# A change to a kernel

A Trainium2 kernel in raw Bass. Each change is traced through the code before it is run; then its result is given, and at the end why.

## The inputs

From the reference program:

~~~python
D_MODEL = 1024
BATCH = 1
SEQ = 512
DEPTH = 1
RWKV_HEAD_DIM = 64
RWKV_HEADS = D_MODEL // (2 * RWKV_HEAD_DIM)
RWKV_WIDTH = RWKV_HEADS * RWKV_HEAD_DIM
DECAY_LORA = 64
ICLR_LORA = 64
GATE_LORA = 128
GN_EPS = 64e-5
N_DIR = 2
DA_HEAD_DIM = 64
DA_HEADS = D_MODEL // (4 * DA_HEAD_DIM)
DA_V_DIM = 2 * DA_HEAD_DIM
DA_QK_WIDTH = DA_HEADS * 2 * DA_HEAD_DIM
DA_V_WIDTH = DA_HEADS * DA_V_DIM
SUBLN_EPS = 1e-5
Q_BLOCK = 128
ROPE_THETA = 500000.0
ROPE_DIM = DA_HEAD_DIM // 4
D_FF = 4 * D_MODEL
PLE_DIM = 256
N_BRANCH = 2
RMS_EPS = 1e-6
RWKV_COLS = 3 * RWKV_WIDTH + N_DIR * DECAY_LORA + N_DIR * ICLR_LORA + GATE_LORA
DA_COLS = 2 * DA_QK_WIDTH + DA_V_WIDTH
GATE_COLS = N_BRANCH * D_MODEL
IN_COLS = RWKV_COLS + DA_COLS + GATE_COLS
CTX_LEN = 256
GRID_W = 64
RET_HEADS = 4
RET_DK = 128
RET_DV = 128
RET_CHUNK = 128
RET_W = RET_HEADS * RET_DV
RET_SCALE = RET_DK ** -0.5
ATT_HEADS = 8
ATT_KV_HEADS = 2
ATT_GROUP = ATT_HEADS // ATT_KV_HEADS
ATT_HD = 64
EPS = 1e-6
def setup_inputs(seed=0):
    out = dict(first_inputs(seed))
    for name, value in second_inputs(seed + 1).items():
        if name != "x":
            out[name + "_2"] = value
    return out
def setup_inputs(seed=0):
    import zlib
    import numpy as np
    out = dict(_drawn_inputs(seed))
    spreads = {}
    factors = {'rwkv_w2': 8.0,
     'rwkv_a2': 7.043,
     'rwkv_k_k': 4.258,
     'rwkv_k_a': 3.56,
     'rwkv_ln_w': 4.355,
     'rwkv_ln_b': 8.0,
     'da_lk1': 5.232,
     'da_lq2': 5.833,
     'da_lk2': 8.0,
     'da_subln_w': 2.758,
     'norm_ple': 8.0,
     'c_ctx_2': 3.975,
     'norm1_g_2': 8.0,
     'norm2_g_2': 22.745,
     'ret_gn_g_2': 8.0,
     'q_norm_g_2': 8.0,
     'k_norm_g_2': 8.0,
     'final_norm_g_2': 7.596}
    for name, (base, spread) in spreads.items():
        noise = np.random.default_rng([zlib.crc32(name.encode()), seed]).standard_normal(out[name].shape)
        drawn = base * np.exp(spread * noise) if base else spread * noise
        out[name] = jnp.asarray(drawn.astype(out[name].dtype))
    for name, factor in factors.items():
        out[name] = (out[name] * factor).astype(out[name].dtype)
    return out
~~~

## The kernel

This version passes the check below. Parts that the changes do not touch are left out, as marked.

~~~python
from contextlib import ExitStack
import numpy as np
import concourse.bass as bass
from concourse import mybir
F32 = mybir.dt.float32
F32R = mybir.dt.float32r
ALU = mybir.AluOpType
ACT = mybir.ActivationFunctionType
AX_X = mybir.AxisListType.X
P = 128
D = 1024
T = 512
TC = 256
KT = D // P
# ... lines 15 to 17 left out
CH = 64
NCH = T // CH
R_TILES = 15
DA_HEADS = 4
FF_GROUPS = 4
# ... lines 23 to 31 left out
KEYS = TC + T
# ... lines 33 to 67 left out
    before = [lambda row, col: row < col, lambda row, col: row > col]
    parts = [before[d](i[:, None] % 64, t64).astype(f) for d in range(2)]
# ... lines 70 to 121 left out
RAW_SLOTS = 4
SPLIT_SLOTS = 3
AHEAD = 2
UNITS_AHEAD = 5
MOD_PARTS = 6
# ... lines 127 to 129 left out
class Job:
    def __init__(self, weight, moving, width=T, unit=None, bank=None):
        self.weight, self.moving, self.width, self.unit, self.bank = weight, moving, width, unit, bank
        self.key = weight if unit is None else (weight, unit)
        self.kt = TILES[weight][2] if unit is None else len(moving)
class Program:
    def __init__(self, nc, ctx, dram):
        self.nc, self.ctx, self.dram = nc, ctx, dram
        self.pair = [ctx.enter_context(nc.psum_tensor(f"pair{i}", [P, 1024], F32)) for i in range(4)]
        self.bank = [self.pair[i // 2][:, 512 * (i % 2):512 * (i % 2) + 512] for i in range(8)]
# ... lines 140 to 144 left out
        self.job_done = self.sem("job_done")
# ... lines 146 to 149 left out
        self.taken = 0
        self.jobs = 0
# ... lines 152 to 158 left out
    def sem(self, name):
        return self.ctx.enter_context(self.nc.semaphore(name))
# ... lines 161 to 165 left out
    def stage_sems_kept(self, prefix, names):
        return {k: self.sem(prefix + k) for k in names}
# ... lines 168 to 174 stand in the diff
                size *= n
            here = at[0]
            at[0] += -(-size // 32) * 32
# ... lines 178 to 183 left out
        for job in jobs:
# ... lines 185 to 199 left out
    def slot_free(self, key):
        n = 1 if key in self.units else 2
        before = [self.half_at[key] + i - 2 * SPLIT_SLOTS for i in range(n)]
        return max([self.last_job[self.half_user[h]] for h in before if h >= 0], default=0)
    def slot(self, key):
        at = self.half_at[key] % (2 * SPLIT_SLOTS)
# ... lines 206 to 229 left out
class Stage:
    jobs = ()
# ... lines 232 to 235 left out
    def before(self, pe, n):
        pass
# ... lines 238 to 243 left out
    def act(self, act, n, bank, done):
        pass
    def dve(self, dve, n, bank, done):
        pass
    def pool(self, pool):
        pass
    def late(self, n):
# ... lines 251 to 253 left out
def gemm_block(pr, hi, lo, stages, first_ahead=(), pe_after=nothing, act_after=nothing, dve_after=nothing, sp_after=nothing,
               sp_between=nothing, between=0, behind=nothing, split_before=0, first_bank=0, sp_first=nothing, pe_first=nothing, pool_first=nothing, act_first=nothing, dve_first=nothing):
    nc = pr.nc
    order = [(stage, n) for stage in stages for n in range(len(stage.jobs))]
    pr.plan([stage.jobs[n] for stage, n in order])
    first, first_split, splits, end = pr.first_job, pr.first_split, len(pr.seq) - pr.first_split, pr.taken
    behind()
    batches, at = [], 0
# ... lines 262 to 367 left out
        self.pr, self.Q, self.out_hi, self.out_lo = pr, Q, out_hi, out_lo
# ... lines 369 to 372 left out
        self.probT, self.oT, self.small, self.lam = (
            scratch("da_" + k, shape) for k, shape in (("probT", [P, TB, T]), ("oT", [P, 4, T]), ("small", [P, 2, 8]), ("lam", [P, 8])))
# ... lines 375 to 403 left out
        pr, nc, s, Q = self.pr, self.pr.nc, self.s, self.Q
# ... lines 405 to 455 left out
        pr, nc, s = self.pr, self.pr.nc, self.s
# ... lines 457 to 499 left out
        pr, nc, s, Q, small = self.pr, self.pr.nc, self.s, self.Q, self.small
# ... lines 501 to 527 left out
        pr, nc, s = self.pr, self.pr.nc, self.s
# ... lines 529 to 553 left out
    def __init__(self, pr, jobs, Q, beside, norm, x_in, consts_in, rstd, start_loads):
        self.pr, self.jobs, self.Q, self.beside, self.norm, self.x_in, self.consts_in, self.rstd = (
            pr, jobs, Q, beside, norm, x_in, consts_in, rstd)
        self.start_loads = start_loads
# ... lines 558 to 608 left out
class Shift(Stage):
    def __init__(self, pr, jobs, U, pad, beside, spill, rstd, gates, activations):
        self.pr, self.jobs, self.U, self.pad, self.beside, self.spill, self.rstd = pr, jobs, U, pad, beside, spill, rstd
        self.gates, self.activations = gates, activations
        self.scaled, self.own, self.added, self.zeroed = (pr.opening("shift_" + k) for k in ("scaled", "own", "added", "zeroed"))
# ... lines 614 to 618 left out
        pr, nc = self.pr, self.pr.nc
# ... lines 620 to 628 left out
    def add(self, dve, n):
        pr, nc, pad, t = self.pr, self.pr.nc, self.pad, RWKV_ORDER[n]
        U = self.U(t)
# ... lines 632 to 656 left out
    def __init__(self, pr, x, x_hi=None, x_lo=None, gain=None):
        self.pr, self.x, self.gain, self.x_hi, self.x_lo = pr, x, gain, x_hi, x_lo
        self.use, self.split = pr.sum_uses, pr.sum_splits
        pr.sum_uses += 1
        pr.sum_splits += gain is not None
    def act(self, act, k):
        if self.gain is not None:
            self.act_hi(act, k)
        self.act_square(act, k)
# ... lines 666 to 668 left out
        pr, nc, u = self.pr, self.pr.nc, self.use
# ... lines 670 to 674 left out
    def dve(self, dve, k):
        if self.gain is not None:
            dve.wait_ge(self.pr.sum_hi, KT * self.split + k + 1)
            self.pr.nc.vector.scalar_tensor_tensor(self.x_lo[:, k, :], self.x[:, k, :], self.gain(k),
                                                   self.x_hi[:, k, :].bitcast(F32), ALU.mult, ALU.subtract)\
                .then_inc(self.pr.sum_lo, 1)
    def dve_add(self, dve, k):
        pr = self.pr
# ... lines 683 to 685 left out
        one = pr.sum_sq[:, 0, :] if k == 1 else pr.sum_acc[:, :]
        pr.nc.vector.tensor_tensor(pr.sum_acc[:, :], one, pr.sum_sq[:, k % 2, :], ALU.add).then_inc(pr.sum_added, 1)
    def pool(self, pool):
        pr, nc, u = self.pr, self.pr.nc, self.use
# ... lines 690 to 701 left out
        pr, nc, u = self.pr, self.pr.nc, self.use
# ... lines 703 to 707 left out
        pr, nc, u = self.pr, self.pr.nc, self.use
# ... lines 709 to 711 left out
        pr, nc, u = self.pr, self.pr.nc, self.use
        act.wait_ge(pr.sum_done, u + 1)
        nc.scalar.activation(rstd, pr.bank[7], ACT.Ln, scale=1.0 / D, bias=pr.eps(0)).then_inc(pr.sum_log, 1)
    def finish_exp(self, act, rstd):
        pr, nc, u = self.pr, self.pr.nc, self.use
        act.wait_ge(pr.sum_log, u + 1)
        nc.scalar.activation(rstd, rstd, ACT.Exp, scale=-0.5).then_inc(pr.sum_rstd, 1)
# ... lines 719 to 728 left out
        self.pr, self.x, self.rstd, self.out_gain, self.first = pr, x, rstd, out_gain, first
# ... lines 730 to 743 left out
        pr, nc = self.pr, self.pr.nc
        k, half = self.steps[i]
# ... lines 746 to 757 left out
        pr, nc, cols = self.pr, self.pr.nc, self.cols(half)
# ... lines 759 to 763 left out
        pr, nc = self.pr, self.pr.nc
# ... lines 765 to 773 left out
        pr, nc, cols = self.pr, self.pr.nc, self.cols(half)
# ... lines 775 to 779 left out
    def dve(self, dve, i):
        for k in self.SCALES.get(self.steps[i], ()):
            self.scale(dve, k, 0)
# ... lines 783 to 788 left out
    def __init__(self, pr, x, hi, lo, gain, shift):
        super().__init__(pr, x, hi, lo, gain)
        self.shift = shift
        self.shift_hi, self.shift_lo = pr.sem("shift_hi"), pr.sem("shift_lo")
# ... lines 793 to 795 left out
        pr, nc, u = self.pr, self.pr.nc, self.use
# ... lines 797 to 799 left out
        x, hi, _ = self.parts(k)
        nc.scalar.activation(hi, x, ACT.Copy, scale=self.gain(k)).then_inc(pr.sum_hi, 1)
# ... lines 802 to 806 left out
        pr, nc = self.pr, self.pr.nc
# ... lines 808 to 813 left out
        x, hi, lo = self.parts(k)
        nc.vector.scalar_tensor_tensor(lo, x, self.gain(k), hi.bitcast(F32), ALU.mult, ALU.subtract).then_inc(pr.sum_lo, 1)
class SplitBefore:
    def __init__(self, pr, hi, lo):
        self.pr, self.w, self.s = pr, pr.taken, len(pr.seq)
        cols, slot = slice(0, TILES[self.w][2] * P), pr.halves // 2 % SPLIT_SLOTS
        self.raw, self.hi, self.lo = pr.raw[:, self.w % RAW_SLOTS, cols], hi[:, slot, cols], lo[:, slot, cols]
    def high(self, act):
        act.wait_ge(*self.pr.landed(self.w))
        self.pr.nc.scalar.copy(self.hi, self.raw).then_inc(self.pr.hi_made, 1)
    def low(self, dve):
        dve.wait_ge(self.pr.hi_made, self.s + 1)
        self.pr.nc.vector.tensor_tensor(self.lo, self.raw, self.hi.bitcast(F32), ALU.subtract).then_inc(self.pr.lo_made, 1)
# ... lines 827 to 835 left out
        self.pr, self.first, self.parts, self.rstd, self.w_hi, self.staged, self.spill = pr, first, parts, rstd, w_hi, staged, spill
        self.hi_made, self.lo_made, self.out, self.stored = (pr.sem("gate_" + k) for k in ("hi", "lo", "out", "stored"))
        self.back = [pr.sem(f"gate_back{i}") for i in range(2)]
        self.tiles, self.point_of, taken = [], {}, 0
# ... lines 840 to 848 left out
        at, pair = self.point_of[j] + 3, self.point_of[j] + 3 - self.start_of_pairs
# ... lines 850 to 861 left out
        pr, nc = self.pr, self.pr.nc
        for at in self.tiles[point]:
# ... lines 864 to 876 left out
    def high(self, act, j):
        pr = self.pr
        act.wait_ge(*pr.landed(self.first + j))
        if j >= 2:
            act.wait_ge(pr.job_done, pr.last_job[self.first + j - 2])
        pr.nc.scalar.copy(self.w_hi[:, j % 2, :], self.weight(j)).then_inc(self.hi_made, 1)
    def low(self, dve, j):
        dve.wait_ge(self.hi_made, j + 1)
        self.pr.nc.vector.tensor_tensor(self.weight_low(j), self.weight(j), self.w_hi[:, j % 2, :].bitcast(F32), ALU.subtract).then_inc(self.lo_made, 1)
    def act(self, act, point):
        pr = self.pr
        for j in range(self.JOBS):
            if self.point_of[j] + 2 == point and j + 2 < self.JOBS:
                self.high(act, j + 2)
    def dve(self, dve, point):
        pr = self.pr
# ... lines 893 to 911 left out
def rwkv_block(pr, U, w_lora, room, spare, gates, back, room_free, earlier, first_weight):
    nc, c = pr.nc, pr.c
    with ExitStack() as ctx:
# ... lines 915 to 941 left out
        TURNED = ((0, "Kt"), (0, "Bh"), (0, "Kh"), (1, "Bh"), (1, "Kh"), (1, "Kt"))
# ... lines 943 to 965 left out
        ORDER = [list(range(NCH)), list(range(NCH))[::-1]]
# ... lines 967 to 1590 left out
        self.pr, self.A, self.B, self.out_hi, self.out_lo = pr, A, B, out_hi, out_lo
# ... lines 1592 to 1596 left out
        self.small, self.qgain = room("at_small", [P, 4, 4]), spare[1]("at_qgain", [P, 1])
# ... lines 1598 to 1606 left out
        self.turned_at, self.added_at = {2: (3,), 4: (4,)}, {1: (2,), 3: (3,), 6: (4,)}
# ... lines 1608 to 1634 left out
        pr, nc, c, s = self.pr, self.pr.nc, self.pr.c, self.s
# ... lines 1636 to 1650 left out
        pr, nc, s = self.pr, self.pr.nc, self.s
# ... lines 1652 to 1663 left out
    def dve(self, dve, h, point):
        pr, nc, s = self.pr, self.pr.nc, self.s
        if (h, point) == (0, 1):
            nc.vector.tensor_scalar(self.qgain[:, :], pr.param("q_norm")(0), ATT_SCALE, None, ALU.mult).then_inc(s["qgain"], 1)
        self.dve_turned(dve, self.turned_in.get((h, point), ()))
        self.dve_added(dve, self.added_in.get((h, point), ()))
    def dve_normed(self, dve, items):
        pr, nc, s = self.pr, self.pr.nc, self.s
# ... lines 1672 to 1694 left out
        pr, nc, s = self.pr, self.pr.nc, self.s
# ... lines 1696 to 1705 left out
        pr, nc, c, s = self.pr, self.pr.nc, self.pr.c, self.s
# ... lines 1707 to 1743 left out
        pr, nc, c, s = self.pr, self.pr.nc, self.pr.c, self.s
# ... lines 1745 to 1779 left out
        pr, nc, c, s = self.pr, self.pr.nc, self.pr.c, self.s
# ... lines 1781 to 1826 left out
        self.pr, self.V = pr, V
# ... lines 1828 to 1867 left out
        for half in range(2):
# ... lines 1869 to 1918 left out
        S = t("scores", [P, 2, TB, T])
        state = t("state", [P, 2, P])
        rstd = decays.turned
# ... lines 1922 to 2085 left out
                    nc.vector.tensor_tensor(out_lo[:, j, :], o[:, j % 2, :], out_hi[:, j, :].bitcast(F32), ALU.subtract).then_inc(s["lo"], 1)
# ... lines 2087 to 2139 left out
    def __init__(self, pr, U, u_gate, g2, rstd, y_hi, y_lo):
        self.pr, self.U, self.u_gate, self.g2, self.rstd, self.y_hi, self.y_lo = pr, U, u_gate, g2, rstd, y_hi, y_lo
        self.first_out, self.summed, self.normed = (pr.passing("ro_" + k) for k in ("first_out", "summed", "normed"))
        (self.landed, self.sg, self.sq, self.var, self.log, self.rstd_made, self.g, self.y, self.hi, self.lo) = (
            pr.passing("ro_" + k) for k in ("in", "sg", "sq", "var", "log", "rstd", "g", "y", "hi", "lo"))
# ... lines 2145 to 2148 left out
        pr, nc, U = self.pr, self.pr.nc, self.U
# ... lines 2150 to 2168 left out
        pr, nc, U = self.pr, self.pr.nc, self.U
# ... lines 2170 to 2189 left out
        pr, nc, U = self.pr, self.pr.nc, self.U
# ... lines 2191 to 2209 left out
    def __init__(self, pr, jobs, G, gates, o_back, beside, load):
        self.pr, self.jobs, self.G, self.gates, self.o_back, self.beside, self.load = pr, jobs, G, gates, o_back, beside, load
        self.sigmoid, self.scaled = pr.passing("merge_sig"), pr.passing("merge_da")
    def before(self, pe, n):
        self.beside.pe(pe, n)
        if n == 0:
            pe.wait_ge(self.o_back, 32)
        if n == 2:
            pe.wait_ge(self.beside.first_out, 1)
        if n == 3:
            pe.wait_ge(self.beside.summed, 1)
# ... lines 2221 to 2231 left out
    def dve(self, dve, n, bank, done):
        self.beside.dve(dve, n)
        dve.wait_ge(self.pr.job_done, done)
        dve.wait_ge(self.sigmoid, n + 1)
        self.pr.nc.vector.tensor_tensor(self.G[:, 8 + n, :], bank, self.G[:, 8 + n, :], ALU.mult).then_inc(self.scaled, 1)
# ... lines 2237 to 2244 left out
    def __init__(self, pr, jobs, G, da, m_hi, m_lo):
        self.pr, self.jobs, self.G, self.da, self.m_hi, self.m_lo = pr, jobs, G, da, m_hi, m_lo
        self.scaled, self.summed, self.hi, self.lo = (pr.passing("merge_" + k) for k in ("rwkv", "sum", "hi", "lo"))
# ... lines 2248 to 2252 left out
    def act(self, act, n, bank, done):
        if n == 0:
            act.wait_ge(self.da.gates.back[0], 16)
            for tile in range(8):
                self.pr.nc.scalar.activation(self.G[:, tile, :], self.G[:, tile, :], ACT.Sigmoid).then_inc(self.da.sigmoid, 1)
        act.wait_ge(self.summed, n + 1)
        self.pr.nc.scalar.copy(self.m_hi[:, n, :], self.G[:, 8 + n, :]).then_inc(self.hi, 1)
    def low(self, dve, n):
        dve.wait_ge(self.hi, n + 1)
        self.pr.nc.vector.tensor_tensor(self.m_lo[:, n, :], self.G[:, 8 + n, :], self.m_hi[:, n, :].bitcast(F32), ALU.subtract)\
            .then_inc(self.lo, 1)
# ... lines 2264 to 2279 left out
    def __init__(self, pr, name, x, moving, norm, gate=None, x_in=None, ready_sem=None):
        self.pr, self.x, self.norm, self.gate, self.x_in, self.ready_sem = pr, x, norm, gate, x_in, ready_sem
        self.jobs = [Job(pr.taken + n, moving) for n in range(KT)]
        self.added = pr.sem(name + "_out")
# ... lines 2284 to 2288 left out
    def act(self, act, n, bank, done):
        if n == KT - 1:
            self.pr.nc.scalar.preload_act_table(ACT.Ln)
        act.wait_ge(self.added, n + 1)
        self.norm.act(act, n)
# ... lines 2294 to 2307 left out
    def __init__(self, *args, last_step, parts_ready, **kwargs):
        super().__init__(*args, **kwargs)
        self.last_step, self.parts_ready = last_step, parts_ready
# ... lines 2311 to 2321 left out
class Modulation:
    def __init__(self, pr, cc, spread, room):
# ... lines 2324 to 2367 left out
    def reduce(self, pe, combo):
# ... lines 2369 to 2371 left out
        at = MOD_PARTS * KT * row + KT * part
# ... lines 2373 to 2377 left out
    def finish(self, dve):
# ... lines 2379 to 2389 left out
        nc.vector.tensor_tensor(pr.gains[:, 3, :], pr.gains[:, 0, :], pr.param_cols("norm_final"), ALU.mult).then_inc(self.made, 1)
# ... lines 2391 to 2393 left out
        nc.vector.tensor_scalar_add(pr.gains[:, 4, :], pr.gains[:, 4, :], RMS_EPS).then_inc(self.made, 1)
# ... lines 2395 to 2410 stand in the diff
    def bank(self, name):
        col = TC * int(name[1])
        return self.pr.bank[4 + "wxyz".index(name[0])][:, col:col + TC]
    def job(self, w, Q, i):
        pr = self.pr
        source, moving, bank = self.UNITS[i]
        if i == 0:
            self.pairs.append(w)
        first, second = pr.raw[:, w % RAW_SLOTS, :], pr.raw[:, (w + 1) % RAW_SLOTS, :]
        raw = {"a11": (first[:, 0:512], pr.landed(w)), "a12": (first[:, 512:1024], pr.landed(w)), "a22": (second[:, 512:1024], pr.landed(w + 1)),
               "s1": (self.sums[0], (self.summed, 4 * Q + 1)), "s2": (self.sums[1], (self.summed, 4 * Q + 2)),
# ... lines 2422 to 2434 stand in the diff
        if Q == 0 and self.UNITS[i][1] in self.turned_ready:
# ... lines 2436 to 2449 stand in the diff
            part = self.parts(Q)[:, t, :]
            self.pr.nc.scalar.activation(part, part, ACT.Relu).then_inc(self.positive, 1)
        for t in range(2):
            part = self.parts(Q)[:, t, :]
# ... lines 2454 to 2474 stand in the diff
            dve.wait_ge(self.joined, 4 * Q + 1)
            nc.vector.tensor_tensor(c[:, 2, :], bank, c[:, 1, :], ALU.add).then_inc(self.joined, 1)
        if i == self.SPREAD:
            dve.wait_ge(self.joined, 4 * Q + 2)
            nc.vector.tensor_tensor(c[:, 1:4:2, :], bank.unsqueeze(1).to_broadcast([P, 2, TC]), c[:, 1:3, :], ALU.add).then_inc(self.joined, 1)
        if i == self.LAST:
            dve.wait_ge(self.joined, 4 * Q + 3)
# ... lines 2482 to 2489 stand in the diff
        pr, nc, w = self.pr, self.pr.nc, self.pairs[Q]
        s1, s2, s4 = self.sums
        first, second = pr.raw[:, w % RAW_SLOTS, :], pr.raw[:, (w + 1) % RAW_SLOTS, :]
        a11, a12, a21, a22 = first[:, 0:512], first[:, 512:1024], second[:, 0:512], second[:, 512:1024]
        source = [source for source, _, _ in self.UNITS]
        def split(name):
            if Q:
                pool.wait_ge(pr.lo_made, pr.split_no[self.pairs[Q - 1], source.index(name)])
# ... lines 2498 to 2500 left out
        nc.gpsimd.tensor_tensor(s1, a21, a22, ALU.add).then_inc(self.summed, 1)
        pool.wait_ge(self.summed, 4 * Q + 1)
        split("s2")
        nc.gpsimd.tensor_tensor(s2, s1, a11, ALU.subtract).then_inc(self.summed, 1)
        nc.gpsimd.tensor_tensor(a21, a11, a21, ALU.subtract).then_inc(self.summed, 1)
        pool.wait_ge(self.summed, 4 * Q + 2)
# ... lines 2507 to 2513 stand in the diff
    halved = 0
    paired = None
    def __init__(self, pr, name, x, moving, f_hi, f_lo, relu, sq, norm, gate=None, modulation=None, mod_from=None, of=None, beside=None):
        self.beside, self.early = beside, nothing
        self.pr, self.x, self.f_hi, self.f_lo, self.relu, self.sq = pr, x, f_hi, f_lo, relu, sq
        self.norm, self.gate, self.modulation, self.mod_from, self.of = norm, gate, modulation, mod_from, of
# ... lines 2520 to 2528 stand in the diff
            order[-3:] = [("down", FF_GROUPS - 1, j, half) for half in range(2) for j in range(KT - 3, KT)]
        weights = [(kind, g, j) for kind, g in ff_order() for j in range(8)]
        self.ups = [sum(k == "up" and half != 0 for k, _, _, half in order[:n]) for n in range(len(order) + 1)]
        self.downs = [sum(k == "down" for k, _, _, _ in order[:n]) for n in range(len(order) + 1)]
        self.jobs = [None if kind == "pair" else Job(pr.taken + weights.index((kind, g, j)), moving if kind == "up" else
                         [(f_hi[:, g % 2, k, self.cols(half)], f_lo[:, g % 2, k, self.cols(half)]) for k in range(KT)],
                         T if half is None else TC) for n, (kind, g, j, half) in enumerate(order)]
# ... lines 2536 to 2542 stand in the diff
            for part, row in modulation.combos:
                step = modulation.steps.index((part, KT - 1, row))
                n = min(m for m in range(len(order)) if len(modulation.steps) * (m + 1) // modulation.spread > step)
                self.due.append(n + 4)
    def cols(self, half):
        return slice(0, T) if half is None else slice(TC * half, TC * half + TC)
# ... lines 2549 to 2555 stand in the diff
            self.of.pe(pe)
        for combo, m in enumerate(self.due):
# ... lines 2558 to 2564 left out
    def act(self, act, n, bank, done):
        nc = self.pr.nc
        kind, g, j, half = self.order[n]
# ... lines 2568 to 2570 left out
                self.of.finish(act, self.pr.rstd[:, 0, :])
        if kind == "up":
# ... lines 2573 to 2584 stand in the diff
            if j == KT - 1:
                nc.scalar.preload_act_table(ACT.Ln)
# ... lines 2587 to 2589 left out
                self.beside.act(act, j)
    def dve(self, dve, n, bank, done):
# ... lines 2592 to 2602 stand in the diff
                self.modulation.begin(dve)
            if self.of is not None:
                self.of.rstd_ready(dve)
        if kind == "up":
            u = self.ups[n]
            if u >= 2:
                dve.wait_ge(self.sq_made, u - 1)
# ... lines 2610 to 2639 left out
    def low(self, dve, u, g, j):
        dve.wait_ge(self.hi, u + 1)
        self.pr.nc.vector.tensor_tensor(self.f_lo[:, g % 2, j, :], self.sq[:, u % 2, :], self.f_hi[:, g % 2, j, :].bitcast(F32), ALU.subtract)\
            .then_inc(self.lo, 1)
# ... lines 2644 to 2657 left out
class ContextNorm:
    def __init__(self, pr, x, sq, rstd, hi, lo):
        self.pr, self.x, self.sq, self.rstd, self.hi, self.lo = pr, x, sq, rstd, hi, lo
        (self.landed, self.squared, self.added, self.summed, self.log, self.rstd_made, self.y_made, self.hi_made, self.lo_made) = (
            pr.sem("ctx_" + k) for k in ("in", "sq", "acc", "sum", "log", "rstd", "y", "hi", "lo"))
# ... lines 2663 to 2665 left out
    def act(self, act, j):
        if j in (4, 5):
            act.wait_ge(self.landed, 16)
            half = slice(4 * (j - 4), 4 * (j - 3))
            self.pr.nc.scalar.activation(self.sq[:, half, :], self.x[:, half, :], ACT.Square).then_inc(self.squared, 1)
    def dve(self, dve):
        dve.wait_ge(self.squared, 2)
        for i, half in enumerate((4, 2, 1)):
            if i:
                dve.wait_ge(self.added, i)
            self.pr.nc.vector.tensor_tensor(self.sq[:, 0:half, :], self.sq[:, 0:half, :], self.sq[:, half:2 * half, :], ALU.add)\
                .then_inc(self.added, 1)
# ... lines 2678 to 2700 left out
    def __init__(self, pr, x, moving, of, modulation, p_raw, p_hi, p_lo, sig, context, acc2):
        self.pr, self.x, self.of, self.modulation, self.context = pr, x, of, modulation, context
        self.p_raw, self.p_hi, self.p_lo, self.sig, self.acc2 = p_raw, p_hi, p_lo, sig, acc2
        self.jobs = [Job(pr.taken + n, moving if n % 2 == 0 else split_parts(p_hi, p_lo, 2)) for n in range(2 * KT)]
        (self.p_in, self.p_hi_made, self.p_lo_made, self.gate, self.sigmoid, self.mul, self.added, self.sq, self.acc2_made) = (
            pr.sem("ple_" + k) for k in ("in", "hi", "lo", "gate", "sig", "mul", "add", "sq", "acc2"))
    def load(self, pool):
        pool.dma_start(self.p_raw[:, :, :], self.pr.dram["p"].rearrange("(k p) t -> p k t", p=P)).then_inc(self.p_in, 16)
    def before(self, pe, n):
        pr, nc = self.pr, self.pr.nc
        if n == 1:
            pe.wait_ge(self.p_lo_made, 1)
            self.of.pe(pe)
            self.context.pe(pe)
# ... lines 2715 to 2789 left out
class SecondIn(Stage):
# ... lines 2791 to 2810 left out
    def before(self, pe, n):
# ... lines 2812 to 2852 left out
    def dve(self, dve, n, bank, done):
        pr, nc = self.pr, self.pr.nc
        if n == 0:
            dve.wait_ge(self.made, 1)
            for k in range(KT + 1):
                if k < KT:
                    if k >= 4:
                        dve.wait_ge(self.lo, k - 3)
                    nc.vector.scalar_tensor_tensor(self.y[:, k % 4, :], self.x[:, k, :], pr.gains[:, 3, k:k + 1], self.factor[:, 0, :],
                                                   ALU.mult, ALU.mult).then_inc(self.y_made, 1)
                if k:
                    dve.wait_ge(self.hi, k)
                    nc.vector.scalar_tensor_tensor(self.a_lo[:, k - 1, :], self.y[:, (k - 1) % 4, :], pr.mod[:, 0, k - 1:k],
                                                   self.a_hi[:, k - 1, :].bitcast(F32), ALU.add, ALU.subtract).then_inc(self.lo, 1)
        k = n - self.SQUARES
        if 1 <= k < KT:
# ... lines 2869 to 2871 left out
            one = pr.sum_sq[:, 0, :] if k == 1 else pr.sum_acc[:, :]
            nc.vector.tensor_tensor(pr.sum_acc[:, :], one, pr.sum_sq[:, k % 2, :], ALU.add).then_inc(self.sq_added, 1)
# ... lines 2874 to 2881 left out
class SecondUp(FeedForward):
    RAW = 3
# ... lines 2884 to 2890 stand in the diff
        (self.turned_raw, self.turned_shift, self.turned_high, self.turned_low) = (
# ... lines 2892 to 2898 stand in the diff
        self.x_hi, self.x_lo, self.y, self.sum_before, self.shifted = x_hi, x_lo, y, before_sum, shifted
        self.y_made, self.y_hi, self.y_lo, self.half_out, self.shift_out, self.shift_in = (
            pr.sem(f"{name}_{k}") for k in ("y", "y_hi", "y_lo", "half", "shift", "shift_in"))
        for n in range(2 * self.RAW):
# ... lines 2903 to 2943 stand in the diff
        return [[n] for n in range(first)] + [[first, first + 1]] + [[n] for n in range(first + 2, len(self.jobs))]
    def before(self, pe, n):
# ... lines 2946 to 2963 left out
    def act(self, act, n, bank, done):
        pr, nc = self.pr, self.pr.nc
        if n == 0:
            self.first_done = done
# ... lines 2968 to 2977 stand in the diff
            act.wait_ge(self.shift_out, u + 1)
            nc.scalar.activation(self.relu[:, u % 2, :], self.relu[:, u % 2, :], ACT.Relu, bias=self.shifted[:, u:u + 1]).then_inc(self.shift_in, 1)
# ... lines 2980 to 2983 left out
    def dve(self, dve, n, bank, done):
        pr, nc = self.pr, self.pr.nc
        if n == 0:
# ... lines 2987 to 2997 stand in the diff
            nc.vector.tensor_tensor(self.shift_step, half[:, 4:8], half[:, 0:4], ALU.subtract).then_inc(self.turned_shift, 1)
# ... lines 2999 to 3007 stand in the diff
        if u >= 2:
            dve.wait_ge(self.sq_made, u - 1)
        if half == 0:
            nc.vector.tensor_copy(self.shifted[:, u:u + 1], bank[:, TC:TC + 1]).then_inc(self.shift_out, 1)
# ... lines 3012 to 3015 left out
def bass_two_blocks(nc, dram, out):
    with ExitStack() as ctx:
# ... lines 3018 to 3031 left out
        pr.mod = pr.tile("mod", [P, 2, 48])
        pr.gains = pr.tile("gains", [P, 5, 8])
# ... lines 3034 to 3038 left out
        pr.sum_sq, pair = pr.tile("norm_sq", [P, 2, T]), pr.tile("norm_pair", [P, 2, T])
        pr.sum_acc, pr.rstd = pair[:, 0, :], pair[:, 1:2, :]
        pr.room_start = -(-(SBUF_END - nc.sbuf_bytes_remaining) // 32) * 32
        U = pr.tile("rwkv_in", [P, R_TILES - 1, T], F32, ctx, side="right")
# ... lines 3043 to 3052 left out
        with ExitStack() as in_scope:
# ... lines 3054 to 3116 left out
            shift = Shift(pr, [Job(pr.taken + 12 + n, h_parts) for n in range(R_TILES)], lambda n: U[:, n, :] if n < R_TILES - 1 else u_gate[:, :], pad, attention, spill, norm_rstd[:, :], gates, activations)
            gemm_block(pr, hi, lo, [da_in, shift], first_ahead=(0, 0, 1), pe_first=warm_up, act_first=table_first, dve_first=derive, pe_after=first_gate, act_after=lambda act: gates.high(act, 1),
                       dve_after=lambda dve: gates.low(dve, 1), sp_after=landed, behind=gates.plan)
        G = pr.room(0, 32)("gates", [P, 2 * KT, T])
# ... lines 3121 to 3152 left out
        f_hi, f_lo = room("ff1_f_hi", [P, 2, KT, T], F32R), room("ff1_f_lo", [P, 2, KT, T], F32R)
# ... lines 3154 to 3164 left out
        A, B = room("att_in", [P, 6, T]), room("att_ctx", [P, 2, TC])
        room = pr.room(86, 128)
        V, W = room("ret_in", [P, 16, T]), room("ret_ctx", [P, 8, TC])
# ... lines 3168 to 3182 left out
        a_hi, a_lo = h_hi, h_lo
# ... lines 3184 to 3188 left out
        norm2 = GainedSum(pr, x, raw_hi, raw_lo, lambda k: pr.gains[:, 2, k:k + 1], pr.mod[:, 0, 24:32])
        norm_out = HalvedSum(pr, "out", x, pr.rstd[:, 0, :], pr.param("final2"), (pr.sum_done, norm2.use + 1))
        out2 = SecondOut(pr, "out2", x, split_parts(a_hi, a_lo, KT), norm2, gate=lambda n: pr.mod[:, 0, 16 + n:17 + n],
                         last_step=last_step, parts_ready=parts_ready)
        pr.taken += KT
# ... lines 3194 to 3207 stand in the diff
            for k in range(KT):
                norm_out.scale(dve, k, 1)
        def store(sp):
            for half in range(2):
                cols = norm_out.cols(half)
                for k in range(0, KT, 2):
# ... lines 3214 to 3220 stand in the diff
        assert pr.taken == len(TILES) == pr.streamed
def columns(v):
# ... lines 3223 to 3228 left out
def lay_out(inputs):
# ... lines 3230 to 3234 left out
    out2 = np.r_[0:512, 512 + heads]
# ... lines 3236 to 3266 left out
def kernel(**inputs):
# ... lines 3268 to 3271 left out
    dram = {k: nc.dram_tensor(f"in_{k}", v.shape, F32, kind="ExternalInput").ap() for k, v in arrays.items()}
# ... lines 3273 to 3276 left out
~~~

## The check

Each version is built for the chip and then run in the instruction-level simulator with its race detector on. The run must end, and the outputs must be finite and agree with the reference within bounds. A version can fail by a data race, a semaphore race, a deadlock, NaN or inf, wrong values, a read of memory that it has not written, or a refusal by the build. The simulator fills memory that was never written with NaN and refuses most reads of bytes that still belong to an earlier tile. The race detector takes semaphore waits and drains, with what follows from them, as order. Queue order serves between TensorE's matmuls and transposes, except in the row-tile case below; on another engine it does not order a compute instruction's write after an earlier compute instruction's read, whatever the distance. It also counts as data races, when nothing orders them, two engines on one PSUM bank and 32-partition quadrant, reads included; two matmuls from different row tiles of one tiling mode into one bank and quadrant; and two Pool instructions in which different Q7 cores both read or both write the same 16 partitions, the cores being counted from each operand's start partition. A wait on an engine's compute instruction covers its earlier compute instructions. Most reads of SBUF or PSUM bytes last written under another tensor's name are refused, padding included.

## Change 1, to the kernel above

~~~diff
--- before.py
+++ after.py
@@ -168,7 +168,7 @@
     def tile(self, name, shape, dtype=F32, ctx=None, side=None):
         return (ctx or self.ctx).enter_context(self.nc.sbuf_tensor(name, shape, dtype, side=side))
     def room(self, start, end):
-        at = [self.room_start + 1024 * start]
+        at = [self.room_start + int(1024 * start)]
         def tile(name, shape, dtype=F32):
             size = 4
             for n in shape[1:]:
@@ -2395,16 +2395,17 @@
     def ready(self, engine):
         engine.wait_ge(self.made, 9)
 class PairedUps:
-    UNITS = (("a11", "b11", "w0"), ("s2", "t2", "x1"), ("a12", "b21", "x0"), ("s3", "t3", "w1"), ("s1", "t1", "y0"), ("s4", "b22", "z0"), ("a22", "t4", "z1"))
+    UNITS = (("a11", "b11", "y0"), ("s2", "t2", "x1"), ("a12", "b21", "x0"), ("s3", "t3", "w0"), ("s1", "t1", "y1"), ("s4", "b22", "z0"), ("a22", "t4", "z1"))
     FIRST, JOIN, NEXT, SPREAD, LAST = 0, 2, 3, 4, 6
-    def __init__(self, pr, name, parts, turned_hi, turned_lo, sums, copy, turned_ready):
+    def __init__(self, pr, name, first, parts, turned_hi, turned_lo, sums, copy, turned_ready):
+        self.first = first
         self.pr, self.sums, self.copy, self.turned_ready = pr, sums, copy, turned_ready
         x_hi, x_lo = parts
-        first, second = slice(0, TC), slice(TC, T)
+        early, late = slice(0, TC), slice(TC, T)
         quarter = lambda k, cols: [(x_hi[:, k + i, cols], x_lo[:, k + i, cols]) for i in range(KT // 2)]
-        self.moving = {"b11": quarter(0, first), "b21": quarter(KT // 2, first), "b22": quarter(KT // 2, second)}
+        self.moving = {"b11": quarter(0, early), "b21": quarter(KT // 2, early), "b22": quarter(KT // 2, late)}
         for t in range(4):
-            self.moving[f"t{t + 1}"] = [(turned_hi[:, t, i, :], turned_lo[:, t, i, :]) for i in range(KT // 2)]
+            self.moving[f"t{t + 1}"] = [(turned_hi[t][:, i, :], turned_lo[t][:, i, :]) for i in range(KT // 2)]
         self.pairs = []
         self.summed, self.copied, self.joined, self.positive, self.squared = (
             pr.sem(f"{name}_{k}") for k in ("w_sum", "copied", "joined", "positive", "squared"))
@@ -2422,13 +2423,17 @@
                "s3": (second[:, 0:512], (self.summed, 4 * Q + 3)), "s4": (self.sums[2], (self.summed, 4 * Q + 4))}
         pr.units[w, i] = raw[source]
         return Job(w, self.moving[moving], TC, unit=i, bank=self.bank(bank))
+    def number(self, g, q):
+        return 4 * (g - self.first) + q
+    def group(self, Q):
+        return Q // 4 + self.first
     def parts(self, Q):
         return (self.ff.relu, self.ff.sq)[Q % 2]
     def quarters(self, Q):
         return self.parts(Q).rearrange("p a (b t) -> p (a b) t", b=2)
     def before(self, pe, Q, i):
         bank = self.UNITS[i][2]
-        if bank == "w1":
+        if bank == "y1":
             pe.wait_ge(self.copied, Q + 1)
         elif Q and bank in ("w0", "x1", "y0", "z0"):
             pe.wait_ge(self.joined, 4 * (Q - 1) + {"w0": 2, "x1": 1, "y0": 3, "z0": 4}[bank])
@@ -2436,14 +2441,14 @@
             pe.wait_ge(*self.turned_ready[self.UNITS[i][1]])
     def act(self, act, Q, i, bank, done):
         if i == self.FIRST:
-            if Q % 4:
-                self.positives(act, Q - 1)
             if Q:
                 act.wait_ge(self.joined, 4 * (Q - 1) + 1)
             act.wait_ge(self.pr.job_done, done)
             self.pr.nc.scalar.copy(self.copy, bank).then_inc(self.copied, 1)
-        if i in (2, 3) and Q % 4:
-            self.high(act, Q - 1, i - 2)
+        if i == 1 and Q % 4:
+            self.positives(act, Q - 1)
+        if i in (3, 4) and Q % 4:
+            self.high(act, Q - 1, i - 3)
     def positives(self, act, Q):
         act.wait_ge(self.joined, 4 * Q + 4)
         for t in range(2):
@@ -2454,21 +2459,21 @@
             act.wait_ge(self.positive, 2 * Q + 1 + t)
             self.pr.nc.scalar.activation(part, part, ACT.Square).then_inc(self.squared, 1)
     def high(self, act, Q, t):
-        ff, g = self.ff, Q // 4 + 1
+        ff, g = self.ff, self.group(Q)
         act.wait_ge(self.squared, 2 * Q + 1 + t)
         if g >= 2:
             act.wait_ge(self.pr.job_done, ff.first_done + ff.last_down[g - 2])
         self.pr.nc.scalar.copy(ff.f_hi[:, g % 2, 2 * (Q % 4) + t, :], self.parts(Q)[:, t, :]).then_inc(ff.hi, 1)
     def dve(self, dve, Q, i, bank, done):
         nc, ff = self.pr.nc, self.ff
-        if i in (3, 4) and Q % 4:
-            self.low(dve, Q - 1, i - 3)
+        if i in (4, 5) and Q % 4:
+            self.low(dve, Q - 1, i - 4)
         dve.wait_ge(self.pr.job_done, done)
         c = self.quarters(Q)
         if i == self.JOIN:
             dve.wait_ge(self.copied, Q + 1)
             if Q < 2:
-                dve.wait_ge(ff.sq_made if Q == 0 else ff.lo, KT)
+                dve.wait_ge(ff.sq_made if Q == 0 else ff.lo, KT * self.first)
             both = self.pr.bank[5].rearrange("p (b t) -> p b t", b=2)
             nc.vector.tensor_tensor(c[:, 0:2, :], both, self.copy.unsqueeze(1).to_broadcast([P, 2, TC]), ALU.add).then_inc(self.joined, 1)
         if i == self.NEXT:
@@ -2482,8 +2487,8 @@
             both = self.pr.bank[7].rearrange("p (b t) -> p b t", b=2)
             nc.vector.tensor_tensor(c[:, 1:3, :], both, c[:, 1:3, :], ALU.add).then_inc(self.joined, 1)
     def low(self, dve, Q, t):
-        ff, g = self.ff, Q // 4 + 1
-        dve.wait_ge(ff.hi, KT + 2 * Q + t + 1)
+        ff, g = self.ff, self.group(Q)
+        dve.wait_ge(ff.hi, KT * self.first + 2 * Q + t + 1)
         self.pr.nc.vector.tensor_tensor(ff.f_lo[:, g % 2, 2 * (Q % 4) + t, :], self.parts(Q)[:, t, :],
                                         ff.f_hi[:, g % 2, 2 * (Q % 4) + t, :].bitcast(F32), ALU.subtract).then_inc(ff.lo, 1)
     def weights(self, pool, Q):
@@ -2507,7 +2512,6 @@
         split("s4")
         nc.gpsimd.tensor_tensor(s4, a12, s2, ALU.subtract).then_inc(self.summed, 1)
     def pool(self, pool):
-        self.ff.pool_turned(pool)
         for Q in range(len(self.pairs)):
             self.weights(pool, Q)
 class FeedForward(Stage):
@@ -2520,9 +2524,9 @@
         self.relu_made, self.sq_made, self.hi, self.lo, self.added = (pr.sem(f"{name}_{k}") for k in ("relu", "sq", "hi", "lo", "added"))
         order = self.order = [(kind, g, j, half) for i, (kind, g) in enumerate(ff_order()) for j in range(8)
                               for half in ((0, 1) if i == 0 and j < self.halved else (None,))
-                              if not (self.paired and kind == "up" and g)]
+                              if not (self.paired and kind == "up" and g >= self.paired.first)]
         if self.paired:
-            for g in range(1, FF_GROUPS):
+            for g in range(self.paired.first, FF_GROUPS):
                 at = min(n for n, (kind, gg, _, _) in enumerate(order) if kind == "down" and gg == g - 1)
                 order[at:at] = [("pair", g, q, i) for q in range(KT // 2) for i in range(len(self.paired.UNITS))]
         if self.halved:
@@ -2536,7 +2540,7 @@
         if self.paired:
             for n, (kind, g, q, i) in enumerate(order):
                 if kind == "pair":
-                    self.jobs[n] = self.paired.job(pr.taken + weights.index(("up", g, 2 * q)), 4 * (g - 1) + q, i)
+                    self.jobs[n] = self.paired.job(pr.taken + weights.index(("up", g, 2 * q)), self.paired.number(g, q), i)
         self.last_down = {g: max(n for n, (k, gg, _, _) in enumerate(order) if k == "down" and gg == g) for g in range(FF_GROUPS)}
         self.due = []
         if modulation is not None:
@@ -2549,7 +2553,7 @@
     def before(self, pe, n):
         kind, g, j, i = self.order[n]
         if kind == "pair":
-            self.paired.before(pe, 4 * (g - 1) + j, i)
+            self.paired.before(pe, self.paired.number(g, j), i)
         if kind == "down" and j == 0:
             pe.wait_ge(self.lo, 8 * (g + 1))
         if n == 1 and self.of is not None:
@@ -2573,12 +2577,12 @@
             act.wait_ge(self.relu_made, self.ups[n] + 1)
             self.square(act, self.ups[n], g, j)
         elif kind == "pair":
-            self.paired.act(act, 4 * (g - 1) + j, half, bank, done)
-        elif self.paired and g < FF_GROUPS - 1 and j < 2:
+            self.paired.act(act, self.paired.number(g, j), half, bank, done)
+        elif self.paired and self.paired.first <= g + 1 < FF_GROUPS and j < 2:
             if j == 0:
-                self.paired.positives(act, 4 * g + 3)
+                self.paired.positives(act, self.paired.number(g + 1, 3))
             for t in range(2 * j):
-                self.paired.high(act, 4 * g + 3, t)
+                self.paired.high(act, self.paired.number(g + 1, 3), t)
         elif g == FF_GROUPS - 1 and self.halved:
             self.norm.act(act, n - len(self.order) + len(self.norm.steps), self.added, self.downs[n] + 1)
         elif g == FF_GROUPS - 1:
@@ -2592,11 +2596,11 @@
         nc, x = self.pr.nc, self.x
         kind, g, j, half = self.order[n]
         if kind == "pair":
-            self.paired.dve(dve, 4 * (g - 1) + j, half, bank, done)
+            self.paired.dve(dve, self.paired.number(g, j), half, bank, done)
             return
-        if self.paired and kind == "down" and g < FF_GROUPS - 1 and j == 1:
+        if self.paired and kind == "down" and self.paired.first <= g + 1 < FF_GROUPS and j == 1:
             for t in range(2):
-                self.paired.low(dve, 4 * g + 3, t)
+                self.paired.low(dve, self.paired.number(g + 1, 3), t)
         dve.wait_ge(self.pr.job_done, done)
         if n == 0:
             if self.modulation is not None:
@@ -2884,7 +2888,7 @@
     SCALED = {2: (0, 1, 2), 3: (3,), 4: (4, 5, 6, 7)}
     SQUARED = {2: 0, 4: 1, 6: 2}
     LOW = {3: 0, 4: 1, 6: 2}
-    TURNED = {8: (0, 1), 9: (2,), 10: (3,)}
+    TURNED = 2
     def __init__(self, pr, name, x, x_hi, x_lo, y, before_sum, shifted, differences, shift_step, paired, *args, **kwargs):
         self.halved = self.RAW
         self.differences, self.shift_step = differences, shift_step
@@ -2892,7 +2896,7 @@
             pr.sem(f"{name}_turned_{k}") for k in ("raw", "shift", "hi", "lo"))
         self.turned_hi, self.turned_lo, sums, copy = paired
         low = lambda n: (self.turned_low, n)
-        self.paired = PairedUps(pr, name, (x_hi, x_lo), self.turned_hi, self.turned_lo, sums, copy,
+        self.paired = PairedUps(pr, name, 2, (x_hi, x_lo), self.turned_hi, self.turned_lo, sums, copy,
                                 {"t1": low(1), "t2": low(5), "t3": low(9), "t4": low(10)})
         self.paired.ff = self
         super().__init__(pr, name, x, split_parts(x_hi, x_lo, KT), *args, **kwargs)
@@ -2903,41 +2907,43 @@
             half, width = self.order[n][3], TC + (2 if n % 2 == 0 else 0)
             self.jobs[n] = Job(self.jobs[n].weight, [(before_sum.x_hi[:, k, half, 0:width], before_sum.x_lo[:, k, half, 0:width])
                                                      for k in range(KT)], width)
-    def pool_turned(self, pool):
-        nc, y, t, h = self.pr.nc, self.y, self.differences, KT // 2
-        first, second = slice(0, TC), slice(TC, T)
-        pool.wait_ge(self.y_made, KT)
-        pool.wait_ge(self.pr.job_done, self.first_job_done + 2 * self.RAW - 1)
-        nc.gpsimd.tensor_tensor(t[:, 0, :, :], y[:, 0:h, second], y[:, 0:h, first], ALU.subtract).then_inc(self.turned_raw, 1)
-        pool.wait_ge(self.turned_raw, 1)
-        nc.gpsimd.tensor_tensor(t[:, 1, :, :], y[:, h:KT, second], t[:, 0, :, :], ALU.subtract).then_inc(self.turned_raw, 1)
-        nc.gpsimd.tensor_tensor(t[:, 2, :, :], y[:, h:KT, second], y[:, 0:h, second], ALU.subtract).then_inc(self.turned_raw, 1)
-        pool.wait_ge(self.turned_raw, 2)
-        nc.gpsimd.tensor_tensor(t[:, 3, :, :], y[:, h:KT, first], t[:, 1, :, :], ALU.subtract).then_inc(self.turned_raw, 1)
+    def turned_at(self, n):
+        kind, g, j, _ = self.order[n]
+        return j if (kind, g) == ("down", self.paired.first - 2) and j < self.TURNED + 4 else None
+    def difference(self, dve, t):
+        nc, y, d, h = self.pr.nc, self.y, self.differences, KT // 2
+        early, late = slice(0, TC), slice(TC, T)
+        one, other = ((y[0][:, :, late], y[0][:, :, early]), (y[1][:, :, late], d[0][:, :, :]), (y[1][:, :, late], y[0][:, :, late]),
+                      (y[1][:, :, early], d[1][:, :, :]))[t]
+        if t in (1, 3):
+            dve.wait_ge(self.turned_raw, t)
+        if t == 0:
+            dve.wait_ge(self.y_made, KT)
+        nc.vector.tensor_tensor(d[t][:, :, :], one, other, ALU.subtract).then_inc(self.turned_raw, 1)
     def turned_shifts(self, t):
         return {1: self.pr.mod[:, 0, 28:32], 2: self.shift_step}.get(t)
     def turned_act(self, act, t):
         nc, shift = self.pr.nc, self.turned_shifts(t)
         act.wait_ge(self.turned_raw, t + 1)
         if shift is None:
-            nc.scalar.copy(self.turned_hi[:, t, :, :], self.differences[:, t, :, :]).then_inc(self.turned_high, 1)
+            nc.scalar.copy(self.turned_hi[t][:, :, :], self.differences[t][:, :, :]).then_inc(self.turned_high, 1)
             return
         act.wait_ge(self.turned_shift, 1)
         for i in range(KT // 2):
-            nc.scalar.activation(self.turned_hi[:, t, i, :], self.differences[:, t, i, :], ACT.Identity, bias=shift[:, i:i + 1])\
+            nc.scalar.activation(self.turned_hi[t][:, i, :], self.differences[t][:, i, :], ACT.Identity, bias=shift[:, i:i + 1])\
                 .then_inc(self.turned_high, 1)
     def turned_dve(self, dve, t):
-        nc, shift, hi = self.pr.nc, self.turned_shifts(t), self.turned_hi.bitcast(F32)
+        nc, shift, hi = self.pr.nc, self.turned_shifts(t), self.turned_hi[t][:, :, :].bitcast(F32)
         made = (0, 1, 5, 9)[t]
         if shift is None:
             dve.wait_ge(self.turned_high, made + 1)
-            nc.vector.tensor_tensor(self.turned_lo[:, t, :, :], self.differences[:, t, :, :], hi[:, t, :, :], ALU.subtract)\
+            nc.vector.tensor_tensor(self.turned_lo[t][:, :, :], self.differences[t][:, :, :], hi, ALU.subtract)\
                 .then_inc(self.turned_low, 1)
             return
         dve.wait_ge(self.turned_shift, 1)
         for i in range(KT // 2):
             dve.wait_ge(self.turned_high, made + i + 1)
-            nc.vector.scalar_tensor_tensor(self.turned_lo[:, t, i, :], self.differences[:, t, i, :], shift[:, i:i + 1], hi[:, t, i, :],
+            nc.vector.scalar_tensor_tensor(self.turned_lo[t][:, i, :], self.differences[t][:, i, :], shift[:, i:i + 1], hi[:, i, :],
                                            ALU.add, ALU.subtract).then_inc(self.turned_low, 1)
     def batches(self):
         first = 2 * self.RAW
@@ -2968,10 +2974,11 @@
             self.sum_before.finish(act, pr.rstd[:, 0, :])
         for k in self.SCALED.get(n, ()):
             act.wait_ge(self.y_made, k + 1)
-            nc.scalar.activation(self.x_hi[:, k, :], self.y[:, k, :], ACT.Identity, bias=pr.mod[:, 0, 24 + k:25 + k])\
+            nc.scalar.activation(self.x_hi[:, k, :], self.y[k // 4][:, k % 4, :], ACT.Identity, bias=pr.mod[:, 0, 24 + k:25 + k])\
                 .then_inc(self.y_hi, 1)
-        for t in self.TURNED.get(n, ()):
-            self.turned_act(act, t)
+        at = self.turned_at(n)
+        if at is not None and at >= self.TURNED:
+            self.turned_act(act, at - self.TURNED)
         if n in self.SQUARED:
             u = self.SQUARED[n]
             act.wait_ge(self.relu_made, u + 1)
@@ -2987,11 +2994,11 @@
             self.sum_before.rstd_ready(dve)
         for k in self.SCALED.get(n, ()) + ((KT,) if n == 4 else ()):
             if k < KT:
-                nc.vector.scalar_tensor_tensor(self.y[:, k, :], self.x[:, k, :], pr.gains[:, 2, k:k + 1], pr.rstd[:, 0, :],
+                nc.vector.scalar_tensor_tensor(self.y[k // 4][:, k % 4, :], self.x[:, k, :], pr.gains[:, 2, k:k + 1], pr.rstd[:, 0, :],
                                                ALU.mult, ALU.mult).then_inc(self.y_made, 1)
             if k:
                 dve.wait_ge(self.y_hi, k)
-                nc.vector.scalar_tensor_tensor(self.x_lo[:, k - 1, :], self.y[:, k - 1, :], pr.mod[:, 0, 23 + k:24 + k],
+                nc.vector.scalar_tensor_tensor(self.x_lo[:, k - 1, :], self.y[(k - 1) // 4][:, (k - 1) % 4, :], pr.mod[:, 0, 23 + k:24 + k],
                                                self.x_hi[:, k - 1, :].bitcast(F32), ALU.add, ALU.subtract).then_inc(self.y_lo, 1)
         if n == 0:
             half = pr.mod[:, 0, 24:32]
@@ -2999,9 +3006,13 @@
         if n >= 2 * self.RAW:
             if n in self.LOW:
                 self.low(dve, self.LOW[n], 0, self.LOW[n])
-            for t in self.TURNED.get(n, ()):
-                self.turned_dve(dve, t)
+            at = self.turned_at(n)
+            if at is not None and at >= self.TURNED:
+                self.turned_dve(dve, at - self.TURNED)
             super().dve(dve, n, bank, done)
+            if at is not None and at < self.TURNED:
+                for t in (2 * at, 2 * at + 1):
+                    self.difference(dve, t)
             return
         u, half = self.ups[n], self.order[n][3]
         dve.wait_ge(pr.job_done, done)
@@ -3194,14 +3205,16 @@
         room = pr.room(56, 128)
         relu, sq = room("ff2_relu", [P, 2, T]), room("ff2_sq", [P, 2, T])
         f_hi, f_lo = room("ff2_f_hi", [P, 2, KT, T], F32R), room("ff2_f_lo", [P, 2, KT, T], F32R)
-        room = pr.room(129, 164)
-        turned_hi, turned_lo = (room(f"ff2_turned_{k}", [P, 4, KT // 2, TC], F32R) for k in ("hi", "lo"))
-        sums = (pr.sum_sq[:, 0, :], pr.sum_sq[:, 1, :], room("ff2_w_sum", [P, T])[:, :])
-        small = room("ff2_shift", [P, SecondUp.RAW + 4 + 1])
+        half = KT // 2
+        turned_y = [pr.room(at, at + 8)(f"ff2_y{i}", [P, half, T]) for i, at in enumerate((129, 154))]
+        turned_hi = [pr.room(at, at + 4)(f"ff2_turned_hi{t}", [P, half, TC], F32R) for t, at in enumerate((129, 133, 154, 158))]
+        differences, turned_lo = ([pr.room(137 + 4 * t, 141 + 4 * t)(f"ff2_{k}{t}", [P, half, TC], dtype) for t in range(4)]
+                                  for k, dtype in (("difference", F32), ("turned_lo", F32R)))
+        sums = (pr.sum_sq[:, 0, :], pr.sum_sq[:, 1, :], pr.room(162, 164)("ff2_w_sum", [P, T])[:, :])
+        small = pr.room(153.25, 154)("ff2_shift", [P, SecondUp.RAW + 4 + 1])
         copy = pr.room(0, 16)("ff2_copy", [P, KT, T])[:, 0, TC:T]
-        ff2 = SecondUp(pr, "ff2", x, a_hi, a_lo, pr.room(80, 96)("ff2_y", [P, KT, T]), norm2, small[:, 0:SecondUp.RAW],
-                       pr.room(112, 128)("ff2_differences", [P, 4, KT // 2, TC]), small[:, SecondUp.RAW:SecondUp.RAW + 4],
-                       (turned_hi, turned_lo, sums, copy), f_hi, f_lo,
+        ff2 = SecondUp(pr, "ff2", x, a_hi, a_lo, turned_y, norm2, small[:, 0:SecondUp.RAW], differences,
+                       small[:, SecondUp.RAW:SecondUp.RAW + 4], (turned_hi, turned_lo, sums, copy), f_hi, f_lo,
                        relu, sq, norm_out, gate=lambda n: pr.mod[:, 0, 40 + n:41 + n])
         pr.taken = out2.jobs[0].weight
         def last_scale(dve):
@@ -3214,7 +3227,6 @@
                     sp.wait_ge(norm_out.scaled, KT * half + k + 2)
                     sp.dma_start(x_view(out)[:, k:k + 2, cols], x[:, k:k + 2, cols]).then_inc(stored, 16)
             sp.wait_ge(stored, 16 * KT)
-        ff2.first_job_done = pr.jobs + len(out2.jobs) + 1
         gemm_block(pr, hi, lo, [out2, ff2], pe_after=lambda pe: norm_out.pe(pe, 1), act_after=lambda act: norm_out.factor(act, 1),
                    dve_after=last_scale, sp_after=store, sp_first=sp_work, pool_first=pool_work, pe_first=pe_work, act_first=act_work,
                    dve_first=dve_work)
~~~

### Trace

1. The diff in order.
 - `room` takes `int(1024 * start)`, so a start of 153.25 KiB is legal.
 - `UNITS` moves a11 to y0, s3 to w0 and s1 to y1 (banks 6, 4, 6); the `copied` wait moves to y1.
 - `PairedUps` gains `first`, now 2, with `number` and `group`; `turned_hi` and `turned_lo` become lists of four.
 - `positives` moves from unit 0 to unit 1, `high` to units 3 and 4, `low` to units 4 and 5.
 - JOIN's thresholds become `KT * self.first` = 16.
 - `pool_turned` goes; the differences move to DVE (`difference`) at down group 0, j = 0 and 1. `turned_act` and `turned_dve` move to j = 2..5.
 - `y` becomes two tensors, and the rooms at 129..164 KiB are laid out anew, with aliases.

2. PSUM banks. Do a11 and s1 collide in bank 6? PE writes y0 at unit 0, ACT copies it out, and unit 4 writes y1 only after `pe.wait_ge(self.copied, Q + 1)`. For Q = 1, unit 0 waits for `joined` 4*0+3 = 3, which is SPREAD of Q = 0, the read of y1. s3 in w0 waits for `joined` 2, the NEXT that read w0. Banks 5 and 7 keep their waits. These waits keep the engines apart.

3. Numbering. `number(2,0)` = 0, `number(3,3)` = 7; `group(7)` = 3. `low` for Q = 0, t = 0 waits for `hi` >= 8*2+0+0+1 = 17, the first after 16 plain ups. JOIN at Q = 0 waits for `sq_made` 16 (relu free), at Q = 1 for `lo` 16 (sq free). Down g = 1 runs positives for `number(2,3)` = 3, and g = 2 for 7. The counts agree. `ff_order` is left out; the insertion before down g-1 and the `g - 2` wait both suit up g before down g-1.

4. Moved `positives`. Formerly `copied` Q+1 came behind a wait for LAST of Q-1. Is JOIN's overwrite still ordered after `low(Q-2)`? JOIN writes c[:, 0:2], which is part 0, read by `low(Q-2, 0)` at unit 4 of Q-1, ahead of SPREAD. PE's unit 0 waits for that SPREAD, and DVE waits for the job. NEXT writes in part 1, read by `low(Q-2, 1)` at unit 5 of Q-1. The cover there would run through LAST, `positives` at unit 1, and a later `hi_made` that DVE's weight splitting waits for. That pacing is in lines left out, so it is not charged.

5. Removed `pool_turned`: its waits were `y_made` >= 8 and the first six halved jobs. The pool's s1 and s2 lie in `pr.sum_sq`, which the norm used. Now s1 reads raw tile w+1, about 24 tiles after the start of this stage, whose raw slot is reused after tile w-3 was split, long after `y_made`. The exact wait is in lines 2498 to 2500, left out. The job-count wait guarded the old aliasing of f_lo, which no longer applies.

6. Space and aliases, in KiB. y0 129..137, y1 154..162, `differences` and `turned_lo` t at 137+4t up to 153, small at 153.25, w_sum 162..164: the room's limit of 164 is the same as before. turned_hi[0] covers 129..133, which is y0 rows k = 0, 1 (2 KiB each); turned_hi[1] covers k = 2, 3; turned_hi[2] and [3] cover y1. Thus ACT's high parts overwrite what the differences read, and must follow the last such read.

7. Who reads y0 last? Difference 0 reads `y[0]` late and early (`turned_raw` 1). Difference 1 reads y1 late and d0 (2). Difference 2 reads `y[1]` late and `y[0]` late (3). Difference 3 reads y1 early and d1 (4). Slot j = 0 issues differences 0 and 1; slot j = 1 issues 2 and 3, after `super().dve`, so after the wait for job 1 and its add. The last reader of y0 is difference 2, of y1 difference 3.

8. What does ACT wait for? At j = 2, `turned_act(act, 0)` does `act.wait_ge(self.turned_raw, t + 1)`, a wait for 1. That covers difference 0 and earlier DVE work, not difference 2. It then copies into turned_hi[0], all of 129..133, including y0[:, 0:2, 256:512], which difference 2 reads on DVE. The two touch the same bytes with no order from `turned_raw`.

9. Could another chain order them? In down group 0 the printed `act` branches do nothing: g + 1 = 1 is below `first` = 2 and g is not the last group. ACT otherwise splits weights. With `AHEAD = 2` and `SPLIT_SLOTS = 3`, splitting job j = 4 reuses the slot of job 1 and waits for job 1 done. Difference 2 is issued by DVE after that same event, behind the add. PE job 1 cannot depend on difference 2. A low part made behind difference 2 would feed job 3 or later, which ACT at j = 2 has no need to await. The slots in ACT's and DVE's programs are not barriers: as the Trainium skill's architecture page says, engines run in parallel and meet only through semaphores. `gemm_block`'s body is left out, but the printed constants give no closing wait.

10. The others of that kind. t = 1 waits for 2 and overwrites y0 k = 2, 3, still read by difference 2 (3). t = 2 waits for 3 and overwrites y1 k = 0, 1, read by difference 3 (4). Only t = 3, waiting for 4, is complete.

11. Is `turned_lo` over `differences` sound? For t = 0, one instruction reads d0 and writes lo0 in place, after ACT's read through `turned_high`. Difference 1's read of d0 is covered by DVE's own wait for `turned_raw` 3. For t = 1 the loop touches disjoint rows i. Difference 3's read of d1 has no printed wait behind it before turned_lo[1], a second weak place of the same class. All operands are SBUF tensors on DVE or ACT, legal.

12. Weighing. Banks, numbering and space hold. The certain fault is that ACT writes turned_hi[0] over y0 behind a wait for `turned_raw` 1, while difference 2 still has to read y0 at count 3. Should ACT win outright, difference 2 would read bytes under another name, but the missing order itself is what stands on every schedule. The forecast is a data race between ACT's write and DVE's read at down group 0.

Verdict before the run: it fails with a data race (chance of passing: 10 in 100).

### Result

The version failed with a data race.

~~~text
RaceCondition: Single-core race (core 0)
WRITE(ff2_turned_hi0_12658) without proper synchronization with prior op READ(ff2_y0_12656) which is DVE instruction #1387, but this WRITE is only synchronized with DVE instructions through #1383.
Prior Instruction I-17808 : DVE TensorTensor out=[dt.float32@ff2_difference2_12664_set:[[1024, 128], [1, 1024]]] in=[dt.float32@ff2_y1_12657_set+256:[[2048, 128], [512, 4], [1, 256]], dt.float32@ff2_y0_12656_set+256:[[2048, 128], [512, 4], [1, 256]]] op=AluOpType.subtract  update:S[ff2_turned_raw]++1
Current Instruction I-16751 : ACT TensorCopy wait:S[ff2_turned_raw]>=1 out=[dt.float32r@ff2_turned_hi0_12658_set:[[1024, 128], [1, 1024]]] in=[dt.float32@ff2_difference0_12662_set:[[1024, 128], [1, 1024]]]  update:S[ff2_turned_hi]++1
~~~

## Trying a fix

Steps 7 and 8 found it: ACT I-16751 writes turned_hi[0] after turned_raw 1, covering DVE through #1383; difference 2, #1387, still reads y0. Steps 10 and 11 name the siblings. Waiting for 4 in turned_act supplies the order for them all, turned_lo[1] over differences[1] included.

~~~diff
--- before.py
+++ after.py
@@ -2925,5 +2925,5 @@
     def turned_act(self, act, t):
         nc, shift = self.pr.nc, self.turned_shifts(t)
-        act.wait_ge(self.turned_raw, t + 1)
+        act.wait_ge(self.turned_raw, 4)
         if shift is None:
             nc.scalar.copy(self.turned_hi[t][:, :, :], self.differences[t][:, :, :]).then_inc(self.turned_high, 1)
~~~

Difference 3 makes count 4, so each turned_hi write follows every difference's reads, and turned_lo follows through turned_high. DVE issues all four by j = 1, ACT first waits at j = 2, and no printed DVE wait before them needs that slot, so no deadlock is expected. Space is unchanged. What could still show is NEXT's overwrite after low(Q-2, 1), or the Pool sums without the old y_made wait; both rest on left-out pacing. Chance of passing: 77 in 100.

The patched version passed the check.

The run confirms that waiting for 4 orders the pair that raced; on a chip the patched version was not run. The patch cures the fault and undoes nothing of the change. For t = 0 the count 3 would do, so ACT's first copy waits for one difference more than it needs. The forecast's two remaining risks, NEXT over `low(Q-2, 1)` and the Pool sums, showed no race. The first does not rest on left-out pacing, as the forecast says: NEXT's printed `dve.wait_ge(self.joined, 4 * Q + 1)` waits for the JOIN of Q, which DVE issues after `low(Q-2, 1)`. For the Pool sums the pacing stays a guess.

## Why change 1 failed

The rule is the check's: semaphore waits, drains and what follows from them are order; slots j = 1 and j = 2 in two engines' programs are not. Before the change, `ff2_y` lay at 80..96 KiB and `turned_hi` started at 129, so `t + 1` had only the operand to cover. On a chip, difference 2 could read new high parts and give wrong values if ACT arrives early (not run).

The trace in hindsight. Steps 6 to 8 decided it and hold, and the message names exactly their pair. Step 9 rested on the left-out body of `gemm_block`; the message confirms that no other chain orders this pair. Step 5's purpose for the removed job wait is doubtful: the six halved jobs that it covered read `before_sum.x_hi` and `before_sum.x_lo`, whose place is in left-out lines, not f_lo. Its raw slots were a guess; the patched version passes without that job wait and keeps those lines, which settles them for the check. The end of step 4 is false: NEXT's cover needs no weight splitting, since its own wait for `joined` 4Q+1 covers DVE's earlier work, `low(Q-2, 1)` included. Step 10's pairs and step 11's second weak place, difference 3's read of d1 before turned_lo[1], are ordered in the patched version, since `turned_high` now follows count 4.

To carry over. When a change lays an output over an input that several instructions read, check that every one of those reads is ordered before the write, not merely the one in the instruction that makes its own operand.
